# A change to a kernel

A Trainium2 kernel in raw Bass. Each change is traced through the code before it is run; then its result is given, and at the end why.

## The inputs

From the reference program:

~~~python
D_MODEL = 1024
BATCH = 1
SEQ = 512
DEPTH = 2
N_MIXERS = 2
MIX_WIDTH = D_MODEL
X_WIDTH = D_MODEL // 4
N_X_HEADS = 4
X_HEAD_DIM = X_WIDTH // N_X_HEADS
SEQ_MIX_WIDTH = MIX_WIDTH - X_WIDTH
LIN_HEAD_DIM = 128
N_LIN_HEADS = SEQ_MIX_WIDTH // LIN_HEAD_DIM
CONV_WIDTH = 4
CHUNK = 64
SB_HEAD_DIM = 64
N_SB_HEADS = SEQ_MIX_WIDTH // SB_HEAD_DIM
SB_BLOCK = 128
N_MEM = 256
D_FF = 4 * D_MODEL
EPS = 1e-6
N_A_LAYERS = (DEPTH + 1) // 2
N_B_LAYERS = DEPTH // 2
IN_A = 4 * SEQ_MIX_WIDTH + 2 * N_LIN_HEADS + X_WIDTH
IN_B = 3 * SEQ_MIX_WIDTH + X_WIDTH
DEPTH_2 = 1
MEM_LEN = 256
POOL_WIDTH = D_MODEL // 2
POOL_WINDOWS = (2, 4, 8, 16)
POOL_GROUPS = len(POOL_WINDOWS)
POOL_GROUP_WIDTH = POOL_WIDTH // POOL_GROUPS
DIFF_HEADS = 4
DIFF_HEAD_DIM = 64
DIFF_V_DIM = 2 * DIFF_HEAD_DIM
Q_WIDTH = DIFF_HEADS * 2 * DIFF_HEAD_DIM
ATTN_WIDTH = DIFF_HEADS * DIFF_V_DIM
MIX_WIDTH_2 = POOL_WIDTH + ATTN_WIDTH
Q_BLOCK = 128
ROPE_THETA = 10000.0
CROSS_HEADS = 4
NORM_EPS = 1e-6
def setup_inputs(seed=0):
    out = dict(first_inputs(seed))
    for name, value in second_inputs(seed + 1).items():
        if name != "x":
            out[name + "_2"] = value
    return out
def setup_inputs(seed=0):
    import zlib
    import numpy as np
    out = dict(_drawn_inputs(seed))
    spreads = {}
    factors = {'mem_norm': 3.485,
     'dt_bias_a': 8.0,
     'g_mix_2': 8.0,
     'pool_scale_2': 8.0,
     'lambda_q1_2': 8.0,
     'lambda_k1_2': 8.0,
     'lambda_q2_2': 4.113,
     'lambda_k2_2': 8.0,
     'g_subln_2': 34.511,
     'g_cross_2': 8.0,
     'g_mem_2': 8.0,
     'g_mlp_2': 16.411,
     'g_final_2': 8.03}
    for name, (base, spread) in spreads.items():
        noise = np.random.default_rng([zlib.crc32(name.encode()), seed]).standard_normal(out[name].shape)
        drawn = base * np.exp(spread * noise) if base else spread * noise
        out[name] = jnp.asarray(drawn.astype(out[name].dtype))
    for name, factor in factors.items():
        out[name] = (out[name] * factor).astype(out[name].dtype)
    return out
~~~

## The kernel

This version passes the check below. Parts that the changes do not touch are left out, as marked.

~~~python
import numpy as np
import concourse.bass as bass
from concourse import mybir
from contextlib import ExitStack
F32 = mybir.dt.float32
F32R = mybir.dt.float32r
ALU = mybir.AluOpType
ACT = mybir.ActivationFunctionType
AX = mybir.AxisListType
P = 128
S = 512
D = 1024
KD = D // P
NB = S // P
MEM = 256
MB = MEM // P
# ... lines 17 to 76 left out
def program(nc, ws, xt_in, memt_in, memt2_in, par_in, con_in, rope_in, rcnt_in, out):
    ctx = ExitStack()
    with ctx:
        def sb(name, shape, dt=F32, scope=ctx, align=32):
            return scope.enter_context(nc.sbuf_tensor(name, shape, dt, align_bytes=align))
        sems = {}
# ... lines 83 to 86 left out
        RSC = sb("RSC", [P, NB])
# ... lines 88 to 90 left out
        MST = sb("MST", [P, 2, 4, NB])
        BG = sb("BG", [P, 12, NB])
        SC = sb("SC", [P, H_LIN, 8, NB])
# ... lines 94 to 103 left out
        XT = sb("XT", [P, KD, S])
# ... lines 105 to 107 left out
        Y = sb("Y", [P, KD, S])
# ... lines 109 to 118 left out
        PS = ctx.enter_context(nc.psum_tensor("PS", [P, 8, 512], F32))
        PSF = PS[:, :, :].rearrange("p b n -> p (b n)")
# ... lines 121 to 162 left out
        with ExitStack() as sc:
# ... lines 164 to 169 left out
            PA = sb("PA", [P, 2, 16 + S], scope=sc)
            LAM = sb("LAM", [P, 8], scope=sc)
            DST = sb("DST", [P, 5, 4 * NB], scope=sc)
            DMX = sb("DMX", [P, 2, 2, NB], scope=sc)
# ... lines 174 to 178 left out
        YF = Y[:, :, :].rearrange("p k n -> p (k n)")
        CONV_IN = [YF[:, 0:515], YF[:, 520:1035]]
        CONV_ACC = [YF[:, 1040:1552], YF[:, 1560:2072]]
        HALF = [YF[:, 2560 + 512 * e:3072 + 512 * e] for e in range(2)]
        HALFT = [YF[:, 1280 + 512 * e:1792 + 512 * e] for e in range(2)]
# ... lines 184 to 220 left out
        def blk(ap, b, n=P):
            return ap[:, b * n:(b + 1) * n]
# ... lines 223 to 265 left out
        def mlp_tiles(L):
            return (UPH, UPL, HH, HL) if L == 2 else (HH, HL, UPH, UPL)
        def head_bank(h):
            return 4 * (h % 2) + (2 if h < 2 else 0)
        POSTS = ["A.post", "A.post2", "B.post", "B.post2"]
# ... lines 271 to 280 stand in the diff
        SB_BASE = (2048, 0)
        SB_OUT = (7, 3)
        def diagonals(ap):
            return ap.rearrange("p (i x n) -> p x i n", i=2, x=5)[:, 3:5, :, :]
        def sb_at(h, i):
# ... lines 286 to 311 left out
        def _(pool):
# ... lines 313 to 341 left out
            sum_squares("mem", MEM)
# ... lines 343 to 350 left out
            def level_masks(g):
                for lv in range(6):
                    for e in range(3):
                        if lv == 0:
                            pool.wait_ge(sems["lt"], 3 * g + e + 1)
                        elif lv >= 2:
# ... lines 357 to 376 left out
            pool.wait_ge(sems["emptied_dve"], emptied("dve", U0["B.mlp"] + 31, 1))
# ... lines 378 to 381 left out
            pool.wait_ge(sems["ma_out"], 16)
            pool.dma_start(MX2[:, :, :], memt2_in).then_inc(sems["mem2_in"], 16)
            for t in range(8):
                pool.wait_ge(sems["emptied_dve"], emptied("dve", U0["C.qk"] + t // 2, t % 2))
# ... lines 386 to 395 left out
        def _(pe):
            I_ = con("ident")
            def mm(o, l, r, start, stop, **kw):
                return pe.matmul(o, l, r, start=start, stop=stop, **kw)
            def sum_tokens(name, nt=NB):
# ... lines 401 to 409 left out
                for b in range(nt):
                    last = mm(PS[:, 4, b:b + 1], blk(SQA[:, :], b), con("ones")[:, 0:1], b == 0, alone,
                              skip_group_check=True)
                if not alone:
                    pe.wait_ge(sems["sq"], m + 1)
                    for b in range(nt):
                        last = mm(PS[:, 4, b:b + 1], blk(SQ[:, m % 4, :], b), con("ones")[:, 0:1], False, True,
                                  skip_group_check=True)
# ... lines 418 to 517 left out
            def memory_rows(u, xh, xl, split=None):
                s = u % 2
                if u == 0:
                    for k in range(KD):
# ... lines 522 to 526 left out
                        for t in range(MB):
# ... lines 528 to 537 left out
                for t in range(MB):
# ... lines 539 to 549 left out
            def value_rows(u, beside):
                s, r = u % 2, u - U0["B.v"]
                pe.wait_ge(sems["lo"], u + 1)
                for t in range(NB):
                    p = 2 * r + t // 2
                    if t % 2 == 0 and p == 0:
                        pe.wait_ge(sems["emptied_dve"], emptied("dve", U0["B.qk"] + 5, 0))
                    elif t % 2 == 0 and p < 3:
                        pe.wait_ge(sems["emptied_dve"], emptied("dve", U0["B.memq"], p - 1))
                    elif t % 2 == 0:
# ... lines 560 to 562 left out
                    for k in range(KD):
                        mm(bank, HH[:, k, xs], WH[s][:, k, :], k == 0, False)
                        mm(bank, HL[:, k, xs], WH[s][:, k, :], False, False)
                        last = mm(bank, HH[:, k, xs], WL[s][:, k, :], False, k == KD - 1)
                        if t % 2 and k == KD - 1:
# ... lines 568 to 603 stand in the diff
                            weigh(i)
                return step
            def cross_attention(q, k, v):
                chunks = 2
                def scores(h):
                    e = h % 2
                    if h != 1:
                        pe.wait_ge(sems["emptied_dve"], emptied("dve", U0["C.cq"] + (2 if h == 0 else 3), 1))
                    if h >= 2:
                        pe.wait_ge(sems["ma_exp"], 4 * (8 + h - 1))
                    for b in range(NB):
                        for c in range(chunks):
                            last = mm(PSF[:, (4 * e) * 512 + b * MEM:(4 * e) * 512 + (b + 1) * MEM], blk(q(h, c), b), k(h, c),
                                      c == 0, c == chunks - 1)
                    last.then_inc(sems["ma_s"], 1)
                def turn(h):
                    e = h % 2
                    pe.wait_ge(sems["ma_p"], 16 + h + 1)
                    for b in range(NB):
                        for m in range(MB):
                            last = pe.transpose(PS[:, head_bank(h) + m, b * P:(b + 1) * P],
                                                PROB[e][:, b * MEM + m * P:b * MEM + (m + 1) * P], I_)
                    last.then_inc(sems["ma_tr"], 1)
                def weigh(h):
                    e = h % 2
                    pe.wait_ge(sems["ma_pt"], 16 + h + 1)
                    for c in range(chunks):
                        for m in range(MB):
                            last = mm(PS[:, head_bank(h) + c, :], v(h, c, m), blk(PROBT[e], m, 512), m == 0, m == MB - 1)
                    last.then_inc(sems["ma_o"], 1)
                scores(0)
                scores(1)
                for h in range(4):
                    if h + 2 < 4:
                        scores(h + 2)
                    turn(h)
                    if h:
                        weigh(h - 1)
                weigh(3)
            def turn_values(name):
                def fn(r):
                    for j in range(2):
                        t = 2 * r + j
                        vi = VIDX[name] + t
                        pe.wait_ge(sems["emptied_dve"], emptied("dve", U0[name] + r, j))
                        if vi >= 2:
                            pe.wait_ge(sems["vrow"], vi - 1)
                        for b in range(NB):
                            last = pe.transpose(PS[:, 5 + t % 2, b * P:(b + 1) * P], blk(Y[:, t % 2, :], b), I_)
# ... lines 653 to 694 left out
            def delta_net():
# ... lines 696 to 754 left out
                                pe.wait_ge(sems["at"], 3 * g + e + 1)
# ... lines 756 to 783 left out
                def recur(g):
                    for b in range(NB):
                        i = 9 * g + 3 * (b - 1)
                        if b:
                            for e in range(3):
                                n = 3 * g + e
                                pe.wait_ge(sems["st"], i + e + 1)
                                mm(PS[:, e, 0:P], blk(WT[e], b), STATE[:, e, :], True, True).then_inc(sems["sc_ws"], 1)
                                mm(PS[:, 5 + e, b * P:(b + 1) * P], STATE[:, e, :], blk(head(0, n), b), True, False)
                        else:
                            for e in range(3):
                                pe.wait_ge(sems["u_sb"], 3 * g + e + 1)
                                mm(PS[:, e, P:2 * P], blk(KDC[e], 0), blk(head(12, 3 * g + e), 0), True, True)                                    .then_inc(sems["sc_k"], 1)
# ... lines 797 to 803 left out
                        for e in range(3):
                            pe.wait_ge(sems["vn"], i + e + 1)
                            if b < NB - 1:
                                mm(PS[:, e, P:2 * P], blk(KDC[e], b), VN[e], True, True).then_inc(sems["sc_k"], 1)
# ... lines 808 to 857 left out
                pe.wait_ge(sems["emptied_dve"], emptied("dve", U0["A.gate"] + 2, 1))
                pe.wait_ge(sems["ma_out"], 8)
# ... lines 860 to 891 left out
            def stick_scores(n):
# ... lines 893 to 897 left out
                for x, h, i in ((0, 0, 4), (1, 1, 0), (2, 0, 0), (3, 1, 1), (4, 0, 1), (5, 1, 2), (6, 0, 2), (7, 1, 3),
# ... lines 899 to 903 left out
                    last = mm(stick_block(n, h, i), KB[hs, g, j * P:(j + 1) * P], QB[hs, g, t * P:(t + 1) * P], x < 3, False,
                              skip_group_check=True)
# ... lines 906 to 908 left out
            def stick_breaking():
                def tails(n):
                    e, c = n % 2, n % 2
                    pe.wait_ge(sems["sb_t"], n + 1)
                    for h in range(2):
                        if c == 0:
                            mm(stick_block(n, h, 0, 2), con("neg_ones"), TAIL[:, e, 256 * h:256 * h + 256], False, False,
                               skip_group_check=True)
                            mm(stick_block(n, h, 2), con("neg_ones"), SP[e][:, sb_at(h, 3):sb_at(h, 3) + P], False, False, skip_group_check=True)
                        else:
                            mm(stick_block(n, h, 0), con("neg_ones"), TAIL[:, e, 256 * h:256 * h + P], False, False,
                               skip_group_check=True)
                            mm(stick_block(n, h, 1, 2), con("neg_ones"), diagonals(SP[e])[:, h, :, :], False, False,
                               skip_group_check=True)
                    for o, w in ((0, 512), (512, 512), (1024, 256)):
                        last = mm(PSF[:, SB_BASE[e] + o:SB_BASE[e] + o + w], con("neg_tri"), SP[e][:, o:o + w], False, True,
                                  skip_group_check=True)
# ... lines 926 to 944 left out
            def layer_c_mixer():
                def scores(h):
                    if h:
                        pe.wait_ge(sems["df_exp"], 8 * h)
                    for c, b in ((0, 1), (1, 3), (0, 3), (1, 2), (0, 2), (1, 0), (0, 0), (1, 1)):
                        if b == 1 and c:
                            pe.wait_ge(sems["df_b"], h + 1)
                        last = mm(PSF[:, score_at(c, b):score_at(c, b) + DF_WID[b]], QC[64 * c:64 * c + 64, h, b * P:(b + 1) * P],
                                  KC[64 * c:64 * c + 64, h, 0:DF_WID[b]], True, True)
                        if b == 1:
                            last.then_inc(sems["df_s" if c else "df_b"], 1)
# ... lines 956 to 980 left out
                def turn(h, r):
# ... lines 982 to 989 left out
                def apply(h, r):
# ... lines 991 to 993 left out
                    for j in ((0,), (1, 3), (2,))[r]:
                        last = mm(PS[:, 6, j * P:S], VC[:, h, j, :], DAT[:, SB_OFF[j]:SB_OFF[j] + SB_WID[j]], r == 0, r == 2,
                                  skip_group_check=True)
# ... lines 997 to 999 left out
                pe.wait_ge(sems["emptied_dve"], emptied("dve", U0["C.gate"] + 3, 1))
# ... lines 1001 to 1029 left out
            def out_between_heads(u):
# ... lines 1031 to 1046 left out
                def head_factors(h):
                    for b in range(NB):
                        last = mm(PS[:, 4 + h, b * P:(b + 1) * P], COEF[:, NB * h + b:NB * h + b + 1].to_broadcast([P, P]),
                                  I_, True, True)
# ... lines 1051 to 1071 left out
            def turn_keys(L):
                pe.wait_ge(sems["emptied_act"], emptied("act", U0["AB"[L] + ".mem"], 1))
                for f in range(2):
                    for t in range(MB):
                        last = pe.transpose(PS[:, 5 + L, f * MEM + t * P:f * MEM + (t + 1) * P], KR[L][:, t, f * P:(f + 1) * P], I_)
# ... lines 1077 to 1082 left out
            sum_tokens("mem", MB)
# ... lines 1084 to 1089 left out
            def beside_gate(n):
                for t in (2 * n, 2 * n + 1):
# ... lines 1092 to 1094 left out
                    for b in range(NB):
                        c = NB * t + b if t < 6 else 256 + NB * (t - 6) + b
                        last = mm(PS[:, 6, c:c + 64], blk(SQ[:, t % 4, :], b), con("ones")[:, 0:64], True, True)
                    last.then_inc(sems["l2ss"], 1)
                if n == 0:
                    pe.wait_ge(sems["emptied_dve"], emptied("dve", U0["A.bg"], 1))
                    for b in range(NB):
                        last = pe.transpose(PS[:, 5, b * 12:(b + 1) * 12], blk(BGT[0:12, :], b), I_[0:12, 0:12])
# ... lines 1103 to 1106 left out
                if n == 4:
# ... lines 1108 to 1110 left out
                    for ty in range(3):
                        last = pe.transpose(PS[0:64, 5, P + ty * P:2 * P + ty * P], ROWS_IN[:, ty, :], I_)
                    last.then_inc(sems["rows_tr"], 1)
            memory_a = memory_beside(0, lambda h: MQ[(h % 2) * 64:(h % 2) * 64 + 64, h // 2, :],
                                     lambda h: KT_MEM[0][(h % 2) * 64:(h % 2) * 64 + 64, h // 2, :],
                                     lambda h, m: V_MEM[0][:, m, h * 64:h * 64 + 64], GATE_PLACES,
                                     lambda: pe.wait_ge(sems["emptied_dve"], emptied("dve", U0["A.memq"], 1)))
# ... lines 1118 to 1128 left out
            memory_b = memory_beside(1, lambda h: MQB[(h % 2) * 64:(h % 2) * 64 + 64, h // 2, :],
                                     lambda h: KT_MEM[1][(h % 2) * 64:(h % 2) * 64 + 64, h // 2, :],
                                     lambda h, m: V_MEM[1][:, m, h * 64:h * 64 + 64], VALUE_PLACES,
                                     lambda: pe.wait_ge(sems["emptied_dve"], emptied("dve", U0["B.memq"], 1)))
# ... lines 1133 to 1138 stand in the diff
            stick_breaking()
            projection("B.out", split="B.mix", order=(6, 7, 0, 1, 2, 3, 4, 5))
            finish_post("B.post", "B.mlp")
            mlp(1)
# ... lines 1143 to 1146 left out
            projection("C.gate", after=lambda r: (sum_tokens if r == 0 else spread_tokens)("mem2", MB) if r < 2 else None)
# ... lines 1148 to 1150 left out
            pe.wait_ge(sems["emptied_dve"], emptied("dve", U0["C.mem"] + 3, 1))
# ... lines 1152 to 1158 left out
        def _(act):
            def A(o, i, f, **kw):
                return act.activation(o, i, f, **kw)
            def split_hi(u, i=None, step=0):
# ... lines 1163 to 1166 left out
                A(WH[s][:, :, :], STG[s][:, :, :], ACT.Copy).then_inc(sems["hi"], 1)
            def split_hi_half(u, half):
                s = u % 2
                ks = slice(4 * half, 4 * half + 4)
                if half == 0:
                    act.wait_ge(sems[f"load{s}"], 16 * (u // 2 + s))
                    act.wait_ge(sems["tile"], 2 * u - 2)
                A(WH[s][:, ks, :], STG[s][:, ks, :], ACT.Copy).then_inc(sems["hi" if half else "hi0"], 1)
            def square(name, k, src, n=S):
# ... lines 1176 to 1178 left out
                elif m >= 4:
                    act.wait_ge(sems["sqa"], added(m - 4))
                A(SQ[:, m % 4, 0:n], src, ACT.Square).then_inc(sems["sq"], 1)
            def operand(q, sums, src, gain, ready, used=None, hh=HH, n=S, k0=0, k1=KD):
                if used is not None:
                    act.wait_ge(sems["tile"], 2 * used)
                for k in range(k0, k1):
                    ready(k)
                    A(hh[:, k, 0:n], src[:, k, 0:n], ACT.Copy, scale=par(gain, k)).then_inc(sems["hh"], 1)
                    square(sums, k, src[:, k, 0:n], n)
            def root(name, nt=NB):
                act.wait_ge(sems["ss"], sums_done(name))
                A(RT[:, 0:nt], PS[:, 4, 0:nt], ACT.Sqrt, scale=1.0 / D, bias=EPST[:, 0:1]).then_inc(sems["sqrt"], 1)
            def factor(name):
                act.wait_ge(sems["bc"], bcast_done(name))
                A(RS[:, :], PS[:, 4, :], ACT.Copy).then_inc(sems["rs"], 1)
            def units(name, norm=None, evac=None, behind=None, post=None):
                def fn(u, i, step):
                    first = u == U0[name] and i is None
                    if post and u == U0[name] + NU[name] - 1:
# ... lines 1199 to 1205 left out
                        A(Y[:, KD - 1, :], bank, ACT.Copy).then_inc(sems["emptied_act"], 1)
# ... lines 1207 to 1222 left out
            def memory_unit(u, dst, norm=None):
                if norm:
                    root(norm, MB)
                    split_hi(u + 2)
                    act.wait_ge(sems["rsc"], sums_done(norm))
                for t in range(MB):
                    act.wait_ge(sems["tile"], 2 * u + t + 1)
                    A(dst(t), PS[:, 2 * (u % 2) + t, 0:UC], ACT.Copy, scale=RSC[:, t:t + 1]).then_inc(sems["emptied_act"], 1)
# ... lines 1231 to 1238 left out
                    act.wait_ge(sems["emptied_dve"], emptied("dve", u, j, i, step))
# ... lines 1240 to 1263 left out
                        act.wait_ge(sems["emptied_dve"], emptied("dve", ub + 28 + r, k % 2))
# ... lines 1265 to 1272 left out
            def out_tile(name, sums):
                def evac(u, i, step, j):
                    k = 2 * (u - U0[name]) + j
                    act.wait_ge(sems["tile"], 2 * u + j + 1)
                    bank = PS[:, 2 * (u % 2) + j, :]
                    square(sums, k, bank)
                    A(Y[:, k, :], bank, ACT.Copy).then_inc(sems["emptied_act"], 1)
                return evac
# ... lines 1281 to 1303 stand in the diff
                    if i < 7:
                        half_soft(a, i + 1)
                    half_turned(a, i)
                    beside(i)
                    half_result(a, i, dst)
            def cross_attention(scale):
                def soft(h):
# ... lines 1311 to 1314 left out
                    for b in range(NB):
                        A(PROB[e][:, b * MEM:(b + 1) * MEM], PSF[:, 2048 * e + b * MEM:2048 * e + (b + 1) * MEM], ACT.Exp,
                          scale=scale, bias=MST[:, e, 1, b:b + 1], accum_out=MST[:, e, 2, b:b + 1]).then_inc(sems["ma_exp"], 1)
                def turned(h):
# ... lines 1319 to 1322 left out
                    A(PROBT[e], PSF[:, head_bank(h) * 512:head_bank(h) * 512 + 1024], ACT.Copy).then_inc(sems["ma_pt"], 1)
# ... lines 1324 to 1339 left out
            def mix_hi(q, k, src):
                A(HH[:, k, :], src, ACT.Copy).then_inc(sems["hh"], 1)
            def delta_net():
                def decay(g):
                    for e in range(3):
# ... lines 1345 to 1347 left out
                            act.wait_ge(sems["at"], n - 2)
                        for b in range(NB):
                            last = A(blk(DT[e], b), PS[:, 3 + e, b * P:(b + 1) * P], ACT.Exp, bias=SC[:, n, 4, b:b + 1])
                        last.then_inc(sems["d_exp"], 1)
                def copies(g, lv, e):
                    act.wait_ge(sems["lv_y"], 21 * g + 3 * lv + e + 1)
                    A(YT[e], PS[:, 3 + e, 0:256], ACT.Copy).then_inc(sems["lv_yc"], 1)
                def values(n):
                    act.wait_ge(sems["vr_mm"], n + 1)
                    act.wait_ge(sems["sc_dve"], 23)
                    for b in range(NB):
                        last = A(blk(QKV[:, 12 + n, :], b), PS[:, value_place(n), b * P:(b + 1) * P], ACT.Copy,
                                 scale=SC[:, n, 2, b:b + 1])
# ... lines 1361 to 1365 left out
                def last_level(g):
                    for e in range(3):
                        act.wait_ge(sems["lv_y"], 21 * g + 18 + e + 1)
                        A(YT[e][64:P], PS[64:P, 3 + e, 0:256], ACT.Copy).then_inc(sems["lv_yc"], 1)
                    for e in range(3):
                        n = 3 * g + e
                        act.wait_ge(sems["lv_p"], 18 * g + 15 + e + 1)
                        A(off_corner(QKV[:, 6 + n, :]), chunks(PS[0:64, e, 0:256]), ACT.Copy, scale=-1.0).then_inc(sems["xf"], 1)
                def solved(g):
                    for e in range(3):
                        n = 3 * g + e
                        act.wait_ge(sems["u_mm"], 2 * n + 1)
                        A(QKV[:, 12 + n, :], PS[:, e, :], ACT.Copy).then_inc(sems["u_sb"], 1)
                def outputs():
                    for e in range(3):
                        act.wait_ge(sems["o_mm"], e + 1)
                        A(QKV[:, e, :], PS[:, 5 + e, :], ACT.Copy).then_inc(sems["osq"], 1)
# ... lines 1383 to 1386 left out
                def roots(g):
                    act.wait_ge(sems["ow"], g + 1)
                    A(NRM[:, 0, :], NRM[:, 0, :], ACT.Sqrt, scale=1.0 / P).then_inc(sems["ort"], 1)
# ... lines 1390 to 1418 left out
                act.wait_ge(sems["ma_out"], 8)
# ... lines 1420 to 1428 left out
            def stick_size(n):
                e = n % 2
                act.wait_ge(sems["sb_z"], n + 1)
                if n >= 2:
                    act.wait_ge(sems["sb_rc"], n - 1)
                A(SP[e], PSF[:, SB_BASE[e]:SB_BASE[e] + SB_ALL], ACT.Abs).then_inc(sems["sb_az"], 1)
            def stick_exp(n):
                act.wait_ge(sems["sb_az"], n + 1)
                A(SP[n % 2], SP[n % 2], ACT.Exp, scale=-1.0).then_inc(sems["sb_e"], 1)
            def stick_log(n):
                act.wait_ge(sems["sb_e"], n + 1)
                A(SP[n % 2], SP[n % 2], ACT.Ln, bias=ONE1[:, 0:1]).then_inc(sems["sb_l"], 1)
            def stick_breaking():
# ... lines 1442 to 1444 left out
                for n in range(12):
# ... lines 1446 to 1449 left out
                    A(AW[e], PSF[:, SB_BASE[e]:SB_BASE[e] + SB_ALL], ACT.Exp).then_inc(sems["sb_a"], 1)
# ... lines 1451 to 1462 left out
            def pair_out(g):
                act.wait_ge(sems["sb_o"], 2 * g + 2)
                A(HH[:, g, :], PS[:, SB_OUT[g % 2], :], ACT.Copy).then_inc(sems["hh"], 1)
            def values(name, dst):
                def fn(r):
                    for j in range(2):
                        t = 2 * r + j
                        act.wait_ge(sems["vtr"], VIDX[name] + t + 1)
                        A(dst[:, t, :, :].rearrange("p b n -> p (b n)"), PS[:, 5 + t % 2, :], ACT.Copy).then_inc(sems["vrow"], 1)
# ... lines 1472 to 1485 left out
            for k in range(0, KD, 2):
                act.wait_ge(sems[f"first{k // 2}"], 16)
                A(WH[0][:, k:k + 2, :], STG[0][:, k:k + 2, :], ACT.Copy).then_inc(sems["hi"] if k == KD - 2 else sems["hi0"], 1)
                act.wait_ge(sems[f"mem_in{k // 2}"], 16)
                for kk in (k, k + 1):
                    A(MH[:, kk, :], MX[:, kk, :], ACT.Copy, scale=par("mem_norm", kk)).then_inc(sems["hh"], 1)
# ... lines 1492 to 1494 left out
            def stream_hi(k0, k1):
                act.wait_ge(sems[f"x_in{k0 // 4}"], 16)
                for k in range(k0, k1):
                    A(HH[:, k, :], XT[:, k, :], ACT.Copy, scale=par("pre_mix0", k)).then_inc(sems["hh"], 1)
            um = U0["A.mem"]
            def memory_tiles(u, dst):
                for t in range(MB):
                    act.wait_ge(sems["tile"], 2 * u + 2)
                    A(dst[:, t, :], early_bank(u, t), ACT.Copy,
                      scale=RSC[:, t:t + 1]).then_inc(sems["emptied_act"], 1)
# ... lines 1505 to 1517 left out
            A(KT_MEM[0][:, :, :].rearrange("p f n -> p (f n)"), PS[:, 5, :], ACT.Copy).then_inc(sems["kv_t"], 1)
# ... lines 1519 to 1523 left out
            A(KT_MEM[1][:, :, :].rearrange("p f n -> p (f n)"), PS[:, 6, :], ACT.Copy).then_inc(sems["kv_t"], 1)
            act.wait_ge(sems["par_in"], 16)
            def conv_tile(u, i, step, j):
                t = 2 * (u - U0["A.qkv"]) + j
                act.wait_ge(sems["emptied_dve"], emptied("dve", u, j, i, step))
# ... lines 1529 to 1531 left out
                A(CONV_ACC[j], CONV_IN[j][:, 0:S], ACT.Copy, scale=w).then_inc(sems["conv0"], 1)
# ... lines 1533 to 1541 left out
            def square_qk(t):
                if t >= 4:
                    act.wait_ge(sems["l2ss"], t - 3)
                elif t == 0:
# ... lines 1546 to 1548 left out
            def decays_1():
                act.wait_ge(sems["bg"], 1)
                A(sm[1], par("a_log", 0, 24), ACT.Exp).then_inc(sems["sc_act"], 1)
                A(sm[5], BG[:, 0:6, :].rearrange("p h b -> p (h b)"), ACT.Exp, scale=-1.0).then_inc(sems["sc_act"], 1)
                act.wait_ge(sems["sc_dve"], 2)
                A(sm[2], sm[2], ACT.Exp, scale=-1.0).then_inc(sems["sc_act"], 1)
                act.wait_ge(sems["sc_act"], 3)
                A(sm[2], sm[2], ACT.Ln, bias=ONE1[:, 0:1]).then_inc(sems["sc_act"], 1)
            def decays_2():
# ... lines 1558 to 1561 left out
                A(SC[:, :, 4, :], gc.rearrange("p (h b) -> p h b", b=NB), ACT.Copy, scale=-1.0).then_inc(sems["sc_act"], 1)
                A(row_in(0), twice, ACT.Copy).then_inc(sems["rows_in"], 1)
                A(row_in(1), twice, ACT.Exp).then_inc(sems["rows_in"], 1)
                A(sm[7], gc, ACT.Exp).then_inc(sems["sc_act"], 1)
                A(SC[:, :, 7, :], PS[:, 5, 96:120].rearrange("p (h b) -> p h b", b=NB), ACT.Exp).then_inc(sems["sc_act"], 1)
            def row_in(ty):
                return ROWS_IN[:, ty, :].rearrange("p (a n) -> p a n", a=2)[:, :, 0:24]
            def decays_3():
                act.wait_ge(sems["sc_dve"], 10)
                A(SC[:, :, 6, :], SMALL[:, 0, :].rearrange("p (h b) -> p h b", b=NB), ACT.Exp).then_inc(sems["sc_act"], 1)
            def beside_memory(i):
# ... lines 1573 to 1575 left out
                elif i == 1:
                    decays_1()
                elif i == 2:
                    split_hi(U0["A.gate"] + 2)
                elif i == 3:
                    square_qk(6)
                    square_qk(7)
                elif i == 4:
                    square_qk(8)
                    square_qk(9)
                elif i == 5:
                    decays_2()
                    split_hi(U0["A.out"])
                elif i == 6:
                    act.wait_ge(sems["rows_tr"], 1)
                    A(ROWS_HI.bitcast(F32R), PS[0:64, 5, P:4 * P], ACT.Copy).then_inc(sems["sc_act"], 1)
                    square_qk(10)
                    square_qk(11)
                elif i == 7:
# ... lines 1595 to 1600 left out
            act.wait_ge(sems["emptied_dve"], emptied("dve", U0["A.gate"] + 2, 1))
            A(LATE[:, :], con("causal_add"), ACT.Copy).then_inc(sems["late_in"], 1)
            A(IDENT4[:, :].rearrange("p (b n) -> p b n", b=NB), bc_blocks(con("ident")), ACT.Copy).then_inc(sems["late_in"], 1)
# ... lines 1604 to 1611 left out
            def value_tiles(r, j):
                u = U0["B.v"] + r
                act.wait_ge(sems["tile"], 2 * u + j + 1)
                for t in (2 * j, 2 * j + 1):
                    last = A(VB[:, 2 * r:2 * r + 2, t, :],
                             PS[:, value_bank(2 * r + j), (t % 2) * UC:(t % 2 + 1) * UC].rearrange("p (a n) -> p a n", a=2),
                             ACT.Copy, scale=RSC[:, t:t + 1])
                last.then_inc(sems["emptied_act"], 1)
            def beside_memory(i):
                if i == 1:
                    value_tiles(0, 0)
                elif i == 2:
                    value_tiles(0, 1)
                elif i == 3:
                    split_hi(U0["B.v"] + 2)
                elif i == 4:
# ... lines 1628 to 1642 stand in the diff
            A(WARM[:, :], EPST[:, :], ACT.Sqrt)
            units("B.out", evac=out_tile("B.out", "B.post"), post="B.post")
            operand("B.mlp", "B.mlp", XT, "pre_mlp1", lambda k: x_new("B.post", k), used=U0["B.mlp"])
            mlp(1)
            operand("C.in", "C.in", XT, "g_mix", lambda k: x_new("B.post2", k), used=U0["C.u"])
# ... lines 1648 to 1652 left out
                act.wait_ge(sems["emptied_dve"], emptied("dve", u, j))
                A(GC_[:, k, :], GC_[:, k, :], ACT.Sigmoid).then_inc(sems["sig"], 1)
            def memory_norm(r):
                if r == 0:
                    act.wait_ge(sems["mem2_in"], 16)
                    for k in range(KD):
                        square("mem2", k, MX2[:, k, :], MEM)
                elif r == 1:
                    root("mem2", MB)
                elif r == 2:
                    act.wait_ge(sems["bc"], bcast_done("mem2"))
                    A(RS2[:, :], PS[:, 4, 0:MEM], ACT.Copy).then_inc(sems["rs"], 1)
            units("C.gate", evac=gate_sig, behind=memory_norm)
            act.wait_ge(sems["lam"], 2)
            A(LAM[:, 2:4], LAM[:, 0:2], ACT.Exp).then_inc(sems["lam_act"], 1)
            act.wait_ge(sems["tile"], 2 * U0["C.mem"])
            for k in range(KD):
                A(MH2[:, k, :], MX2[:, k, :], ACT.Copy, scale=par("g_mem", k)).then_inc(sems["hh"], 1)
            def exponentials(h, c):
# ... lines 1672 to 1675 left out
                elif h >= 2:
                    act.wait_ge(sems["df_tr"], 3 * h - 3)
                for b in range(NB):
                    o, n = DF_OFF[b], DF_WID[b]
                    A((DP1 if c else DP0[h % 2])[:, o:o + n], PSF[:, score_at(c, b):score_at(c, b) + n], ACT.Exp, scale=64 ** -0.5,
                      bias=DMX[:, c, 1, b:b + 1], accum_out=DST[:, c, NB * h + b:NB * h + b + 1]).then_inc(sems["df_exp"], 1)
            def turned_weights(h, r):
# ... lines 1683 to 1686 left out
                A(DAT[:, 512 * r:512 * r + n], PS[:, 7, 0:n], ACT.Copy).then_inc(sems["df_at"], 1)
            def memory_values(r):
                act.wait_ge(sems["tile"], 2 * (U0["C.mem"] + r) + 2)
                act.wait_ge(sems["rsc"], sums_done("mem2"))
                for t in range(MB):
                    A(CV[:, t, UC * (r - 4):UC * (r - 3)], PS[:, 5, t * UC:(t + 1) * UC], ACT.Copy, scale=RSC[:, t:t + 1])\
# ... lines 1693 to 1698 left out
            for h in range(4):
# ... lines 1700 to 1714 left out
                A(QC[:, h, :], PS[:, 6, :], ACT.Copy)
# ... lines 1716 to 1718 left out
            A(RMSD, RMSD, ACT.Sqrt, scale=1.0 / P, bias=EPST[:, 0:1]).then_inc(sems["df_rt"], 1)
# ... lines 1720 to 1726 left out
                        lambda k: act.wait_ge(sems["emptied_dve"], emptied("dve", U0["C.out"] + k // 2, k % 2)),
# ... lines 1728 to 1739 left out
        def _(dve):
# ... lines 1741 to 1776 left out
            def scaled_to(dst, name):
                def evac(u, i, step, j):
                    t = 2 * (u - U0[name]) + j
                    o = dst(t) if i is None else dst(i * (2 * step) + t)
                    tt(o, PS[:, 2 * (u % 2) + j, :], RS[:, :], ALU.mult).then_inc(sems["emptied_dve"], 1)
                return evac
            def add_to(dst, name):
                def evac(u, i, step, j):
                    k = 2 * (u - U0[name]) + j
                    tt(dst[:, k, :], dst[:, k, :], PS[:, 2 * (u % 2) + j, :], ALU.add).then_inc(sems["emptied_dve"], 1)
                return evac
            def mlp(L):
                name = "ABC"[L] + ".mlp"
                ub = U0[name]
                dst = XT if L == 2 else Y
# ... lines 1792 to 1796 left out
                    stt(RR[:, t % 2, :], bank, 0.0, RS[:, :], ALU.max, ALU.mult).then_inc(sems["emptied_dve"], 1)
                    dve.wait_ge(sems["emptied_dve"], emptied("dve", u, j, i, step))
# ... lines 1799 to 1802 left out
                def down(u, i, step, t, j):
                    dve.wait_ge(sems["tile"], lin(2 * u + j + 1, 2 * step, i))
                    tt(dst[:, t, :], dst[:, t, :], PS[:, 2 * (u % 2) + j, :], ALU.add).then_inc(sems["emptied_dve"], 1)
# ... lines 1806 to 1834 left out
            def post_and_operand(post, gain, q, gain_in):
# ... lines 1836 to 1846 left out
                for k in range(KD):
                    dve.wait_ge(sems["y_scaled"], n + k + 1)
                    tt(XT[:, k, :], XT[:, k, :], PS[:, 5 + k % 2, :], ALU.add).then_inc(sems["x_new"], 1)
                    if k + 1 < KD:
                        scaled(k + 1)
# ... lines 1852 to 1860 stand in the diff
                e, n = i % 2, 8 * a + i
                dve.wait_ge(sems["ma_exp"], 2 * n + 2)
                dve.reciprocal(MST[:, e, 3, 0:2], MST[:, e, 2, 0:2]).then_inc(sems["ma_ri"], 1)
                dve.wait_ge(sems["ma_ri"], n + 1)
                p = HALF[e].rearrange("p (b m) -> p b m", b=2)
                tt(p, p, MST[:, e, 3, 0:2].unsqueeze(2).to_broadcast([P, 2, MEM]), ALU.mult).then_inc(sems["ma_p"], 1)
            def memory_half(a, i):
                half_normalise(a, i)
                if i + 1 < 8:
                    half_top(a, i + 1)
            def cross_attention(scale):
# ... lines 1872 to 1878 stand in the diff
                    dve.tensor_scalar(MST[:, e, 1, :], MST[:, e, 0, :], -scale, None, ALU.mult).then_inc(sems["ma_nm"], 1)
                def normalise(h):
                    e = h % 2
                    n = 16 + h
                    dve.wait_ge(sems["ma_exp"], 4 * n - 28)
                    dve.reciprocal(MST[:, e, 3, :], MST[:, e, 2, :]).then_inc(sems["ma_ri"], 1)
                    dve.wait_ge(sems["ma_ri"], n + 1)
                    p = PROB[e].rearrange("p (b m) -> p b m", b=NB)
                    tt(p, p, MST[:, e, 3, :].unsqueeze(2).to_broadcast([P, NB, MEM]), ALU.mult).then_inc(sems["ma_p"], 1)
# ... lines 1888 to 1899 left out
            def delta_net():
# ... lines 1901 to 1916 left out
                        tt(AT[e], PS[:, e, :], DT[e], ALU.mult).then_inc(sems["at"], 1)
# ... lines 1918 to 1961 left out
                def recur(g):
                    for b in range(NB):
                        i = 9 * g + 3 * (b - 1)
                        if b:
                            for e in range(3):
                                dve.wait_ge(sems["sc_ws"], i + e + 1)
                                tt(VN[e], blk(QKV[:, 12 + 3 * g + e, :], b), PS[:, e, 0:P], ALU.subtract).then_inc(sems["vn"], 1)
# ... lines 1969 to 2026 left out
            def stick_breaking():
                def softplus(n):
                    e, c = n % 2, n % 2
                    dve.wait_ge(sems["sb_l"], n + 1)
                    stt(SP[e], PSF[:, SB_BASE[e]:SB_BASE[e] + SB_ALL], 0.0, SP[e], ALU.max, ALU.add).then_inc(sems["sb_sp"], 1)
# ... lines 2032 to 2065 left out
                    tt(Y[:, t % 2, :], PS[:, 2 * (u % 2) + j, :], RS[:, :], ALU.mult).then_inc(sems["emptied_dve"], 1)
                return evac
            dve.wait_ge(sems["gains_in"], 16)
            for k in range(0, KD, 2):
# ... lines 2070 to 2076 left out
                operand_lo("mem", MX, "mem_norm", MH, ML, MEM, k, k + 2)
# ... lines 2078 to 2082 left out
            invert("mem", MB)
# ... lines 2084 to 2092 left out
                tt(CONV_IN[j][:, 3:3 + S], PS[:, 2 * (u % 2) + j, :], RS[:, :], ALU.mult).then_inc(sems["emptied_dve"], 1)
# ... lines 2094 to 2109 left out
                    tt(BGT[0:12, :], PS[0:12, 2 * (u % 2), :], RS[0:12, :], ALU.mult).then_inc(sems["emptied_dve"], 2)
# ... lines 2111 to 2129 left out
            def marks():
                one = con("ident")
                for pattern, c in (("p (h b) -> p h b", slice(0, 6)), ("p (h b) -> p b h", slice(8, 12))):
                    sc(dve.tensor_reduce(sm[2][:, c], one[:, 0:24].rearrange(pattern, b=NB), AX.X, ALU.add))
                    sc(dve.tensor_reduce(sm[3][:, c], one[:, 32:56].rearrange(pattern, b=NB), AX.X, ALU.add))
# ... lines 2135 to 2143 left out
            def decays_3():
                dve.wait_ge(sems["sc_act"], 7)
                sc(tt(hb(sm[0]), hb(PS[:, 5, 96:120]), SC[:, :, 4, :], ALU.add))
                sc(tt(SC[:, :, 5, :], hb(sm[2]), hb(sm[7]), ALU.mult))
            def rows():
# ... lines 2149 to 2155 stand in the diff
            def decays_4():
                dve.wait_ge(sems["l2ss"], 12)
                sc(dve.tensor_scalar(SC[:, :, 3, :], hb(PS[:, 6, 256:280]), EPS, P * P * EPS, ALU.add, ALU.mult))
            def gate_tile(u, i, step, j):
                t = 2 * (u - U0["A.gate"]) + j
                dve.wait_ge(sems["tile"], 2 * u + j + 1)
                tt(TMP[t // 3][t % 3][:, :], PS[:, 2 * (u % 2) + j, :], RS[:, :], ALU.mult).then_inc(sems["emptied_dve"], 1)
            half_top(0, 0)
            for r in range(NU["A.gate"]):
                u = U0["A.gate"] + r
                for i in ((0, 1, 2, 3), (4, 5, 6), (7,))[r]:
# ... lines 2167 to 2170 left out
                    elif i == 1:
                        decays_1()
                    elif i == 3:
                        decays_2()
                    elif i == 5:
# ... lines 2176 to 2198 left out
                    .then_inc(sems["emptied_dve"], 1)
# ... lines 2200 to 2211 left out
            for n in range(2):
                dve.tensor_tensor_reduce(out=PA[:, n, 64:128], in0=par(("lq1", "lq2")[n], 0, 64), in1=par(("lk1", "lk2")[n], 0, 64),
                                         scale=1.0, scalar=0.0, op0=ALU.mult, op1=ALU.add, accum_out=LAM[:, n:n + 1])\
# ... lines 2215 to 2217 left out
            def pool_windows(g):
# ... lines 2219 to 2223 left out
                    dve.wait_ge(sems["emptied_dve"], emptied("dve", U0["C.u"] + 1, 1))
                else:
                    dve.wait_ge(sems["pool_z"], g)
                for lv in range(g + 1):
                    dve.wait_ge(sems["pool_s"], before + lv)
                    dst = PA[:, lv % 2, :]
                    sh = 2 ** lv
                    tt(dst[:, 16:16 + S], src[:, 16:16 + S], src[:, 16 - sh:16 - sh + S], ALU.add).then_inc(sems["pool_s"], 1)
                    src = dst
# ... lines 2233 to 2282 left out
            def memory_keys(r):
                dve.wait_ge(sems["tile"], 2 * (U0["C.mem"] + r) + 2)
                dve.wait_ge(sems["rs"], copies_done("mem2"))
                tt(CK[:, 2 * r:2 * r + 2, :], PS[:, 5, :].rearrange("p (f n) -> p f n", f=2),
                   RS2[:, :].unsqueeze(1).to_broadcast([P, 2, MEM]), ALU.mult).then_inc(sems["emptied_dve"], 2)
# ... lines 2288 to 2424 left out
    def const(name, v, at=0):
# ... lines 2426 to 2454 left out
~~~

## The check

Each version is built for the chip and then run in the instruction-level simulator with its race detector on. The run must end, and the outputs must be finite and agree with the reference within bounds. A version can fail by a data race, a semaphore race, a deadlock, NaN or inf, wrong values, a read of memory that it has not written, or a refusal by the build. The simulator fills memory that was never written with NaN and refuses most reads of bytes that still belong to an earlier tile.

## Change 1, to the kernel above

~~~diff
--- before.py
+++ after.py
@@ -271,10 +271,18 @@
         FILL = (2, 5)
         PAIRED = ("A.mlp", "B.qk", "B.mlp", "C.u")
         VIDX = {"C.v": 0}
-        MEM_BANKS = ((4, 7), (3, 7))
-        GATE_PLACES = {"scores": 0, "turn": 8, "weigh": 12, "every": 5}
-        VALUE_PLACES = {"scores": 1, "turn": 16, "weigh": 24, "every": 10}
-        STICK_PLACE = 62
+        PAIR_SCORES = (((4, 0), (4, 256)), ((3, 256), (6, 256)))
+        PAIR_TURNED = 7
+        def pair_score(a, x):
+            bank, col = PAIR_SCORES[a][x]
+            return PS[:, bank, col:col + MEM]
+        def pair_scores(a):
+            if a == 0:
+                return PS[:, 4, :].rearrange("p (x n) -> p x n", x=2)
+            return PSF[:, 1024:4096].rearrange("p (x n) -> p x n", x=2)[:, :, 768:1024]
+        GATE_PLACES = {"scores": (0, 1), "turn": 8, "weigh": 12, "every": 5}
+        VALUE_PLACES = {"scores": (1, 1), "turn": 15, "weigh": 22, "every": 8}
+        STICK_PLACE = 72
         def value_bank(p):
             return (p + 2) % 3
         SB_BLOCKS = (((3, 0), (3, 1), (3, 2), (3, 3), (0, 0)), ((2, 0), (2, 1), (1, 0), (2, 2), (1, 1)))
@@ -568,36 +576,36 @@
                             last.then_inc(sems["tile"], 1)
                         beside(32 * r + 8 * t + k)
             def memory_beside(a, q, k, v, places, ready):
-                sbank, tbank = MEM_BANKS[a]
-                def scores(i):
-                    h, half = i // 2, i % 2
+                tbank = PAIR_TURNED
+                def scores(i, x):
+                    pair, b = i // NB, i % NB
                     if i:
                         pe.wait_ge(sems["ma_exp"], 2 * (8 * a + i))
                     else:
                         ready()
-                    for b in range(2):
-                        last = mm(PS[:, sbank, b * MEM:(b + 1) * MEM], blk(q(h), 2 * half + b), k(h), True, True)
-                    last.then_inc(sems["ma_s"], 1)
+                    if x and a == 0:
+                        pe.wait_ge(sems["ma_s"], 2 * i + 1)
+                    h = 2 * pair + x
+                    mm(pair_score(a, x), blk(q(h), b), k(h), True, True).then_inc(sems["ma_s"], 1)
                 def turn(i):
                     pe.wait_ge(sems["ma_p"], 8 * a + i + 1)
                     if i:
                         pe.wait_ge(sems["ma_out"], 8 * a + i)
-                    for b in range(2):
-                        for m in range(MB):
-                            last = pe.transpose(PS[:, tbank, m * MEM + b * P:m * MEM + (b + 1) * P],
-                                                HALF[i % 2][:, b * MEM + m * P:b * MEM + (m + 1) * P], I_)
+                    for n in range(2 * MB):
+                        last = pe.transpose(PS[:, tbank, n * P:(n + 1) * P], blk(HALF[i % 2], n), I_)
                     last.then_inc(sems["ma_tr"], 1)
                 def weigh(i):
-                    h = i // 2
                     pe.wait_ge(sems["ma_pt"], 8 * a + i + 1)
                     for m in range(MB):
-                        last = mm(PS[64 * (h % 2):64 * (h % 2) + 64, tbank, 0:MEM], v(h, m), blk(HALFT[i % 2], m, MEM),
-                                  m == 0, m == MB - 1)
+                        for x in range(2):
+                            last = mm(PS[64 * x:64 * x + 64, tbank, 0:P], v(2 * (i // NB) + x, m), blk(HALFT[i % 2], MB * x + m),
+                                      m == 0, m == MB - 1, skip_group_check=True)
                     last.then_inc(sems["ma_o"], 1)
                 def step(n):
                     for i in range(8):
-                        if n == places["every"] * i + places["scores"]:
-                            scores(i)
+                        for x in range(2):
+                            if n == places["every"] * i + places["scores"][x]:
+                                scores(i, x)
                         if n == places["every"] * i + places["turn"]:
                             turn(i)
                         if n == places["every"] * i + places["weigh"]:
@@ -1133,6 +1141,7 @@
             def beside_values(n):
                 memory_b(n)
                 if n == STICK_PLACE:
+                    pe.wait_ge(sems["ma_exp"], 32)
                     stick_scores(0)
             for r in range(NU["B.v"]):
                 value_rows(U0["B.v"] + r, beside_values)
@@ -1281,23 +1290,21 @@
             def x_new(name, k):
                 act.wait_ge(sems["x_new"], 8 * POSTS.index(name) + k + 1)
             def half_soft(a, i):
-                sbank, e = MEM_BANKS[a][0], i % 2
+                e = i % 2
                 act.wait_ge(sems["ma_nm"], 8 * a + i + 1)
                 if i >= 2:
                     act.wait_ge(sems["ma_tr"], 8 * a + i - 1)
-                for b in range(2):
-                    A(HALF[e][:, b * MEM:(b + 1) * MEM], PS[:, sbank, b * MEM:(b + 1) * MEM], ACT.Exp, scale=64 ** -0.5,
-                      bias=MST[:, e, 1, b:b + 1], accum_out=MST[:, e, 2, b:b + 1]).then_inc(sems["ma_exp"], 1)
+                for x in range(2):
+                    A(HALF[e][:, x * MEM:(x + 1) * MEM], pair_score(a, x), ACT.Exp, scale=64 ** -0.5,
+                      bias=MST[:, e, 1, x:x + 1], accum_out=MST[:, e, 2, x:x + 1]).then_inc(sems["ma_exp"], 1)
             def half_turned(a, i):
                 act.wait_ge(sems["ma_tr"], 8 * a + i + 1)
                 if i >= 2:
                     act.wait_ge(sems["ma_o"], 8 * a + i - 1)
-                A(HALFT[i % 2], PS[:, MEM_BANKS[a][1], :], ACT.Copy).then_inc(sems["ma_pt"], 1)
+                A(HALFT[i % 2], PS[:, PAIR_TURNED, :], ACT.Copy).then_inc(sems["ma_pt"], 1)
             def half_result(a, i, dst):
-                h = i // 2
                 act.wait_ge(sems["ma_o"], 8 * a + i + 1)
-                A(dst[64 * (h % 2):64 * (h % 2) + 64, h // 2, (i % 2) * MEM:(i % 2 + 1) * MEM],
-                  PS[64 * (h % 2):64 * (h % 2) + 64, MEM_BANKS[a][1], 0:MEM], ACT.Copy).then_inc(sems["ma_out"], 1)
+                A(blk(dst[:, i // NB, :], i % NB), PS[:, PAIR_TURNED, 0:P], ACT.Copy).then_inc(sems["ma_out"], 1)
             def memory_halves(a, dst, beside):
                 half_soft(a, 0)
                 for i in range(8):
@@ -1628,15 +1635,13 @@
                     value_tiles(1, 0)
                 elif i == 5:
                     value_tiles(1, 1)
-                    stick_size(0)
-                elif i == 6:
-                    stick_exp(0)
-                elif i == 7:
-                    stick_log(0)
             act.preload_act_table_set("natural_log_exp_and_others")
             act.wait_ge(sems["rsc"], sums_done("B.in"))
             memory_halves(1, MO, beside_memory)
+            stick_size(0)
+            stick_exp(0)
             value_tiles(2, 0)
+            stick_log(0)
             value_tiles(2, 1)
             split_hi(U0["B.out"])
             stick_breaking()
@@ -1852,9 +1857,8 @@
                     operand_lo(q, XT, gain_in, k0=k, k1=k + 1)
             def half_top(a, i):
                 e, n = i % 2, 8 * a + i
-                dve.wait_ge(sems["ma_s"], n + 1)
-                dve.tensor_reduce(MST[:, e, 0, 0:2], PS[:, MEM_BANKS[a][0], :].rearrange("p (b m) -> p b m", b=2), AX.X, ALU.max)\
-                    .then_inc(sems["ma_max"], 1)
+                dve.wait_ge(sems["ma_s"], 2 * n + 2)
+                dve.tensor_reduce(MST[:, e, 0, 0:2], pair_scores(a), AX.X, ALU.max).then_inc(sems["ma_max"], 1)
                 dve.wait_ge(sems["ma_max"], n + 1)
                 dve.tensor_scalar(MST[:, e, 1, 0:2], MST[:, e, 0, 0:2], -(64 ** -0.5), None, ALU.mult).then_inc(sems["ma_nm"], 1)
             def half_normalise(a, i):
@@ -1872,7 +1876,7 @@
                 def top(h):
                     e = h % 2
                     n = 16 + h
-                    dve.wait_ge(sems["ma_s"], n + 1)
+                    dve.wait_ge(sems["ma_s"], 32 + h + 1)
                     dve.tensor_reduce(MST[:, e, 0, :], PSF[:, 2048 * e:2048 * e + 1024].rearrange("p (b m) -> p b m", b=NB),
                                       AX.X, ALU.max).then_inc(sems["ma_max"], 1)
                     dve.wait_ge(sems["ma_max"], n + 1)
@@ -2149,7 +2153,7 @@
                 dve.wait_ge(sems["sc_act"], 8)
                 lo = ROWS_HI[32:64]
                 sc(tt(lo.bitcast(F32R), PS[32:64, 5, P:4 * P], lo, ALU.subtract))
-                dve.wait_ge(sems["ma_s"], 8)
+                dve.wait_ge(sems["ma_s"], 16)
                 for ty in range(3):
                     sc(tt(chunks(ROWS[ty]), ROWS_HI[:, ty * P:(ty + 1) * P].unsqueeze(1).to_broadcast([64, NB, P]),
                           MARK.unsqueeze(2).to_broadcast([64, NB, P]), ALU.mult))
~~~

### Trace

1. The hunks in order.
- Constants: `MEM_BANKS` goes. `PAIR_SCORES` puts layer A's scores in bank 4 at columns 0 and 256, and layer B's in bank 3 column 256 and bank 6 column 256. Bank 7 stays the turned bank. The places change, and `STICK_PLACE` goes from 62 to 72.
- `memory_beside`: step i is now (head pair i//4, token block i%4) and x picks the head. `ma_s` rises twice per step.
- `beside_values`: a wait on `ma_exp` 32 before `stick_scores(0)`.
- ACT: `half_soft`, `half_turned`, `half_result` follow the new layout. `stick_size/exp/log(0)` move behind `memory_halves`.
- DVE: `half_top` waits `2 * n + 2`, cross `top` waits `32 + h + 1`, and `rows` waits 16.

2. Addresses of `pair_scores(1)`. `PSF[:, 1024:4096]` splits into two runs of 1536, each sliced 768:1024. The first starts at 1024 + 768 = 1792 = 3*512 + 256, which is bank 3 column 256. The second is 3328 = 6*512 + 256, bank 6 column 256. Both equal `pair_score(1, x)`. The operand is [128, 2, 256], a single PSUM input to a reduction, and it gives [128, 2] for `MST[:, e, 0, 0:2]`. For a=0, bank 4 splits into 256 + 256. Shapes agree.

3. Can the two score matmuls of one step collide? `q(h)` starts at partition 64*(h%2), and h = 2*pair + x, so x=0 and x=1 are different row tiles. The Trainium skill (PSUM) says that different row tiles must not write one bank at once. For a=0 both write bank 4, and x=1 carries `pe.wait_ge(sems["ma_s"], 2 * i + 1)`. Values: scores(0,0) makes 1 and x=1 waits 1; at i=4, eight earlier increments plus one make 9, and the wait is 9; at i=7 it is 15. For a=1 the banks are 3 and 6, so no wait is needed. The x=1 start in bank 4 clears written bits, not data, and x=0's group is already stopped. Closed.

4. Reuse of the score banks. scores(i, x) waits `ma_exp` 2*(8a+i), which is both exponentials of step i-1, the last readers after `half_top`. At a=1, i=3 that is 22 = 16 + 6. At i=0 `ready()` waits for B.memq's last tile. Is bank 6 free then? Its printed earlier uses are `turn_keys(1)`, the l2 sums, delta outputs and the post adds. The post adds read `PS[:, 5 + k % 2, :]` and raise `x_new`, on which the B operands depend before B.qk can run. Bank 3 was projection output, emptied in DVE order no later than the count `ready()` waits for. `value_bank` only gives 2, 0, 1. Nothing printed overlaps.

5. Stick scores against bank 6. `SB_BASE[0]` = 2048 with the spans 512, 512, 256 of `tails` covers banks 4, 5 and columns 0:256 of bank 6. The columns differ from the pair scores, but the bank and quadrants are the same, so PE against ACT would collide. `pe.wait_ge(sems["ma_exp"], 32)` precedes it: 16 from a=0 plus 16 from a=1, every exponential. `half_top(1, 7)` precedes those through `ma_nm`. Place 72 comes after the last scores at 8*7+1 = 57 and turn(7) at 71, so PE has already issued what the wait needs. Closed.

6. Turn and weigh layout. `HALF` holds x*256 + m*128, block n = 2x + m. The transpose puts block n at bank 7 columns n*128, and `HALFT` copies it. `weigh` reads block `MB * x + m`, with `v(2 * (i // NB) + x, m)`: x and m match. The output [64, 128] goes to partitions 64x. The order is m=0 x=0, m=0 x=1, m=1 x=0, m=1 x=1, two open groups in one bank. x=0 owns quadrants 0-1 and x=1 owns 2-3; the zero region is per quadrant, so neither start clears the other. Column tiles may share a bank on disjoint partitions. The increment sits on the last matmul, and matmuls complete in order.

7. Result. `blk(dst[:, i // NB, :], i % NB)` takes partitions 0:64 from head 2*pair and 64:128 from 2*pair+1, at tokens 128*(i%4). The old code placed head h at partitions 64*(h%2), plane h//2. Same final layout; plane 0 still completes with i=3. Bank 7 is safe: weigh waits `ma_pt`, turn(i) waits `ma_out` 8a+i.

8. Deadlock in B.v. PE order: s at 8i+1, turn at 8i+15, weigh at 8i+22, so s0 s1 t0 s2 w0 t1 s3 w1. ACT order: soft0, soft1, turned0, result0, soft2, turned1, beside1, result1. s2 needs soft1, which precedes turned0 and so does not need w0. t1 needs result0, which needs w0, already issued. s3 needs soft2, after result0. No cycle.
 The value tiles on ACT sit before `half_result`. beside(1) needs the tile increment at n=15, and t2 at 31 is the first PE wait on result1. beside(2) needs n=31, and t3 stands at 39. beside(4) needs n=47; t5 is at 55. beside(5) needs n=63; t6 is also at 63 and waits result5. In `value_rows`, `last.then_inc(sems["tile"], 1)` precedes `beside(...)`, so the increment is issued before t6. That is the tightest spot, and it closes. Last weigh is 56 + 22 = 78, below the 96 of three 32-slot rows.

9. The A side. Scores x=1 come at 5i+1, turn 5i+8, weigh 5i+12: residues 0, 1, 3, 2. s(i,1) still precedes t(i-1) at 5i+3, and ACT's work behind turned(i-1) depends on that turn anyway. The slots of `beside_gate` are not printed, but the late half moves one slot only and stays ahead of the same turn.

10. Semaphore totals. `ma_s` ends at 32 after B, and cross `top(h)` waits 33 + h. `rows` waits 16, all of A's scores, as 8 meant before. `half_top` waits 2n+2: 2, 10 at n=4, 32 at n=15. `ma_exp`, `ma_p`, `ma_tr`, `ma_pt`, `ma_o`, `ma_out` keep their totals (32, then 16 each), so `4 * (8 + h - 1)` and 16 + h + 1 still fit.

11. The moved stick work. `stick_size(0)` waits `sb_z` 1 from place 72; ACT reaches it after result7, which needs w7 at 78, later on PE. PE's slot 80 waits on an earlier value tile, presumably `value_tiles(1, 0)` (the line is omitted), done in beside(4). `stick_log(0)` waits `sb_e` from the exp before it. The DVE order around B.v is not printed; nothing printed makes it need `sb_l` before the memory halves finish.

12. Weighing. No fault was found. Riskiest is bank 6 shared by layer B's second head and stick block 4; the `ma_exp` 32 wait closes it, and the row-tile pair in bank 4 is closed by the `ma_s` wait. Remaining doubt lies in omitted lines that could still hold an old `ma_s` count. The forecast is a pass.

Verdict before the run: it passes the check (chance of passing: 84 in 100).

### Result

The version passed the check. It also gave the right result on a Trainium2 chip.

## Why change 1 passed

A near version failed with a data race:

~~~text
PsumBankConflict: PSUM bank conflict (core 0): PE WRITE(PS) and the earlier PE WRITE(PS) both use PSUM bank 4, partitions 0-31, and nothing orders them: the earlier instruction is PE instruction #718 and engine PE is only synchronized with PE instructions through #690. PSUM collision: two Tensor Engine matmuls from different row tiles (stationary operands at SBUF partitions 0 and 64, tiling mode 64x128) write the same PSUM bank quadrant (partitions 0-127 and 0-127) without ordering. The PE array runs different row tiles of one tiling mode concurrently; on trn2 this is NRT error 1004 (PSUM_COLLISION) at 4 or more fp32 columns per matmul and silently wrong sums at 1-2 columns.
[cut]
~~~

From that version to this one:

~~~diff
--- before.py
+++ after.py
@@ -584,4 +584,6 @@
                     else:
                         ready()
+                    if x and a == 0:
+                        pe.wait_ge(sems["ma_s"], 2 * i + 1)
                     h = 2 * pair + x
                     mm(pair_score(a, x), blk(q(h), b), k(h), True, True).then_inc(sems["ma_s"], 1)
~~~

The riskiest spot is layer A's score pair. `q(h)` starts at partition `(h % 2) * 64`, so `scores(i, 0)` and `scores(i, 1)` are different row tiles, and `PAIR_SCORES` puts both in bank 4, columns 0 and 256. The skill page on PSUM gives the deciding rule: different row tiles must not write one bank at the same time, disjoint columns included, and software must order them.

`pe.wait_ge(sems["ma_s"], 2 * i + 1)` does that. Each matmul raises `ma_s` by 1, so 2i increments precede step i and the count reaches 2i+1 only when x=0 of that step has completed: 1 at i=0, 15 at i=7.

The near version lacks only this wait under `if x and a == 0`. Its message names bank 4, stationary operands at partitions 0 and 64 and tiling mode 64x128, with PE synchronized only through #690 while the earlier write is #718. That fits the x=0 and x=1 matmuls of one layer A step; it does not print which step. Its status 1004 agrees with the skill page; a chip run of that version is not shown.

Layer B needs no such wait: bank 3 takes only x=0, bank 6 only x=1. The kernel before the change put one head, so one row tile, in each step, and `ma_exp` separated steps.

The trace in hindsight. The forecast was right. Step 3 decided it: it named the row-tile hazard in bank 4 and closed it with the very line that the near version lacks, with wait values 1, 9 and 15, which recount correctly.

Step 9 rested on the unprinted slots of `beside_gate`, and step 11 on an omitted wait ("presumably `value_tiles(1, 0)`") and an unprinted DVE order. The result settles that neither broke this version, and that no left-out wait on `ma_s` holds a stale count that fails the check.

To carry over. When a change makes neighbouring matmuls use different heads, check whether, in one tiling mode, their stationary operands start at different partitions and they write the same PSUM bank quadrant; if so, a wait or an explicit drain must stand between them, since disjoint columns and PE queue order do not suffice.
